# A change to a kernel

A Trainium2 kernel in raw Bass. Each change is traced through the code before it is run; then its result is given, and at the end why.

## The inputs

From the reference program:

~~~python
D_MODEL = 1024
BATCH = 1
SEQ = 128
DEPTH = 2
DEC_BATCH = 1
DEC_SEQ = 256
PAST_LEN = 128
F32 = jnp.float32
GRID_W = 64
N_HEADS = 8
N_KV_HEADS = 2
GQA_GROUP = N_HEADS // N_KV_HEADS
HEAD_DIM = 128
ATTN_W = N_HEADS * HEAD_DIM
KV_W = N_KV_HEADS * HEAD_DIM
WINDOW = 128
Q_BLOCK = 128
BAND = Q_BLOCK + 2 * WINDOW
ROPE_BASE = 10000.0
ROPE_PAIRS_PER_AXIS = HEAD_DIM // 4
D_RNN = 1024
LRU_BLOCKS = 16
LRU_BW = D_RNN // LRU_BLOCKS
LRU_C = 8.0
CONV_W = 4
CONV_LEFT = 2
N_EXPERTS = 16
N_GROUPS = 4
EXPERTS_PER_GROUP = N_EXPERTS // N_GROUPS
TOP_K = 2
D_EXPERT = 512
N_ADA = 6
EPS = 1e-6
IN_SPLITS = [ATTN_W, ATTN_W + KV_W, ATTN_W + 2 * KV_W, ATTN_W + 2 * KV_W + D_RNN,
             ATTN_W + 2 * KV_W + 2 * D_RNN, ATTN_W + 2 * KV_W + 2 * D_RNN + D_MODEL]
IN_COLS = ATTN_W + 2 * KV_W + 2 * D_RNN + 2 * D_MODEL
kernel_name = "hybrid_dit_prefix_swa_rglru_moe_step"
~~~

The reference program's inputs, by name, type and shape:

~~~text
x_prompt: float32 [1, 128, 1024]
x_sample: float32 [1, 256, 1024]
cache_k: float32 [1, 2, 128, 2, 128]
cache_v: float32 [1, 2, 128, 2, 128]
state_h: float32 [1, 2, 2, 1024]
c: float32 [1, 1024]
c_ctx: float32 [1024]
norm1_g: float32 [2, 1024]
norm2_g: float32 [2, 1024]
w_ada: float32 [2, 1024, 6144]
b_ada: float32 [2, 6144]
w_in: float32 [2, 1024, 5632]
conv_w: float32 [2, 4, 1024]
conv_b: float32 [2, 1024]
lru_wa: float32 [2, 2, 16, 64, 64]
lru_ba: float32 [2, 2, 1024]
lru_wx: float32 [2, 2, 16, 64, 64]
lru_bx: float32 [2, 2, 1024]
lru_lambda: float32 [2, 2, 1024]
attn_sink: float32 [2, 8]
w_attn_proj: float32 [2, 1024, 1024]
w_rnn_proj: float32 [2, 1024, 1024]
w_out: float32 [2, 1024, 1024]
router_w: float32 [1024, 16]
router_b: float32 [16]
w_gate_up: float32 [2, 16, 1024, 1024]
w_down: float32 [2, 16, 512, 1024]
final_norm_g: float32 [1024]
~~~

## The kernel

This version passes the check below. Parts that the changes do not touch are left out, as marked.

~~~python
import math
from contextlib import ExitStack
import numpy as np
import concourse.bass as bass
from concourse import mybir
F32 = mybir.dt.float32
F32R = mybir.dt.float32r
BF16 = mybir.dt.bfloat16
U32 = mybir.dt.uint32
I32 = mybir.dt.int32
ALU = mybir.AluOpType
ACT = mybir.ActivationFunctionType
AX = mybir.AxisListType
P = 128
D = 1024
KT = D // P
DEPTH = 2
CTX, LAT = 128, 256
T = CTX + LAT
TT = T // P
HEADS, KVH, HD = 8, 2, 128
GRP = HEADS // KVH
SCALE = HD ** -0.5
LATK = LAT + P
NADA = 6
NE, NG, EG = 16, 4, 4
DE = 512
EPS = 1e-6
# ... lines 29 to 34 stand in the diff
MORE = (2 * T - 1) // CAP
BLOCKS = NE + MORE
EVEN = BLOCKS + BLOCKS % 2
SEG = 3
CW = CTX + SEG + LAT
# ... lines 40 to 45 left out
ADA_FIRST = range(4)
# ... lines 47 to 63 left out
SPOTS = 8
# ... lines 65 to 68 left out
def chunk_slots():
    last, slot_uses, spot_uses, out = [-1] * SPOTS, [0] * SLOTS, [0] * SPOTS, []
# ... lines 71 to 83 left out
SPLIT = [(kind, n) for kind in ("q", "xr", "gr", "ap", "rp", "wo") for n in range(KT)]
SPLIT_AT = {t: n for n, t in enumerate(SPLIT)}
# ... lines 86 to 89 left out
UNITS = [(h, b) for h in range(HEADS) for b in range(3)]
# ... lines 91 to 93 left out
def gemm_order():
    o = [(0, "ada", c) for c in ADA_START]
    for l in range(DEPTH):
# ... lines 97 to 112 left out
                o += [(l, "gate_a", i - KT), (l, "gate_x", i - KT)]
        for kind in ("ap", "rp", "wo"):
            for n in range(KT):
# ... lines 116 to 124 stand in the diff
    o += [(l, "kc", 0) for l in range(DEPTH)]
    for l in range(DEPTH):
        o += [(l, "mod", c) for c in range(4, 8)]
        for i in range(len(UNITS)):
            o.append((l, "pt", i))
            if i in (3, 7):
# ... lines 131 to 140 stand in the diff
def build(nc, x_prompt, x_sample, cache_k, cache_v, state_h, c, c_ctx, norm1_g, norm2_g, w_ada, b_ada,
          w_in, conv_w, conv_b, lru_wa, lru_ba, lru_wx, lru_bx, lru_lambda, attn_sink, w_attn_proj,
          w_rnn_proj, w_out, router_w, router_b, w_gate_up, w_down, final_norm_g,
          consts, y_prompt, y_sample, new_k, new_v, new_h):
    ctx = ExitStack()
    with ctx:
        sb_at = {}
        def sb(name, shape, dt=F32):
            sb_at[name] = nc.sbuf_base, shape
            return ctx.enter_context(nc.sbuf_tensor(name, shape, dt))
        def sb_r(name):
            base, shape = sb_at[name]
            return nc.alloc_sbuf_tensor_at(name + "_r", shape, F32R, offset=-(-base // 32) * 32)
        sems = {}
        def S(name):
            if name not in sems:
                sems[name] = ctx.enter_context(nc.semaphore(name))
            return sems[name]
        ring = sb("ring", [P, SLOTS, KT * CHUNK])
        xT = sb("xT", [P, KT, T])
        hT = sb("hT", [P, KT, T])
# ... lines 162 to 169 left out
        xc = sb("xc", [P, KT, CW])
# ... lines 171 to 175 left out
        ident, rotm, cosT, sinT = con[:, 0:128], con[:, 128:256], con[:, 256:512], con[:, 512:768]
        mask = [con[:, 768:896], con[:, 896:1024]]
        before = con[:, 1024:1152]
# ... lines 179 to 185 left out
        sel_e = con[:, 1193 + BLOCKS + CAP:1193 + BLOCKS + CAP + NE]
        ones = sb("ones", [P, P])
# ... lines 188 to 191 left out
        modT = sb("modT", [P, 48, 2])
        modA = sb("modA", [P, 4, KT, 2])
# ... lines 194 to 199 left out
        rs = hyb[:, 0:T]
        pr = sb("pr", [P, 2, LATK])
        pt = sb("pt", [P, 2, LATK])
        smx = sb("smx", [P, 2, 8])
        tmp = sb("tmp", [P, 7, CW])
# ... lines 205 to 210 left out
        rw = sb("rw", [P, KT, 32])
        rt = pt[:, :, :].rearrange("p i n -> p (i n)")[:, 0:14 * TT * NE].rearrange("p (i t e) -> p i t e", i=14, t=TT)
        rt4 = sb("rt4", [P, 10, TT * NG])
        rt1 = sb("rt1", [P, 4, TT])
# ... lines 215 to 220 stand in the diff
        gates = sb("gates", [P, 2, TT])
        posu = sb("posu", [P, 2, TT], U32)
        nrt = sb("nrt", [P, 4])
        nri = sb("nri", [1, 1 + MORE], I32)
        ids = sb("ids", [P, BLOCKS], U32)
# ... lines 226 to 228 left out
        grf = gr[:, :, :].rearrange("p k t -> p (k t)")
        gaf = ga[:, :, :].rearrange("p k t -> p (k t)")
        gbf = gb[:, :, :].rearrange("p k t -> p (k t)")
# ... lines 232 to 248 left out
        def place(name, after, past=0, dt=F32):
            base = -(-sb_at[after][0] // 32) * 32 + past
# ... lines 251 to 268 left out
        y_rows = gbf
        gain_row = nc.alloc_sbuf_tensor_at("gain_row", [P, D], F32, offset=-(-sb_at["kT"][0] // 32) * 32)
        row_sums = [rt4[:, i, 0:TT] for i in range(5)]
        vrow = gaf[:, 0:DEPTH * 2 * P].rearrange("p (l i n) -> p l i n", l=DEPTH, i=2)
# ... lines 273 to 281 stand in the diff
        G, TB, SB, OB = banks[0:3], banks[3:5], banks[5:7], banks[7]
# ... lines 283 to 288 stand in the diff
            return G[G_AT[g] % 3]
        def g_free(g):
            return S(f"gbank_read{G_AT[g] % 3}")
        def g_read(eng, g):
            eng.wait_ge(g_free(g), G_AT[g] // 3 + 1)
        def t_ready(eng, g):
            eng.wait_ge(S("tran_done"), T_AT[g] + 1)
            return TB[T_AT[g] % 2]
        def t_free(g):
            return S(f"tbank_read{T_AT[g] % 2}")
        def t_read(eng, g):
            eng.wait_ge(t_free(g), T_AT[g] // 2 + 1)
        def split_no(l, kind, n):
            return l * len(SPLIT) + SPLIT_AT[kind, n]
        def w_high_part(kind, n):
            at = SPLIT_AT[kind, n]
            return w_parts[at % PAIRS_OF_PARTS][0] if at < EARLY else late_high[at % LATE_HIGHS]
        def w_low_part(l, kind, n):
            at = SPLIT_AT[kind, n]
# ... lines 308 to 351 left out
        STREAM = [slice(0, CTX), slice(CTX, T)]
# ... lines 353 to 406 left out
        def _(pe):
            def g_take(g):
                n = G_AT[g]
                if n >= 3:
                    pe.wait_ge(S(f"gbank_read{n % 3}"), n // 3)
                return G[n % 3]
# ... lines 413 to 417 left out
            def run_on(bank, times, width=512):
                for _ in range(times):
                    pe.matmul(bank[:, 0:width], ident, con[:, 256:256 + width], start=True, stop=True)
# ... lines 421 to 442 left out
            def modulation(l, cc):
                s = weights(l, f"ada{cc}")
                bank = g_take((l, "ada", cc))
                for k in range(KT):
                    g = 32 * (k % 4)
                    mm = pe.matmul(bank[g:g + 32, :], cpad[:, k, :], slot_kn(s)[:, k, :],
                                   start=(k < 4), stop=(k >= 4), tile_position=(0, g))
                mm.then_inc(S("gemm_done"), 1)
            def mod_sum(l, cc):
                g_read(pe, (l, "ada", cc))
                bank = t_take((l, "mod", cc))
                for j in range(4):
                    mm = pe.matmul(bank[:, 2 * j:2 * j + 2], adap[:, cc % 2, j * P:(j + 1) * P], sumsel,
                                   start=(j == 0), stop=(j == 3), skip_group_check=True)
                mm.then_inc(S("tran_done"), 1)
# ... lines 458 to 486 left out
            def vectors_turned(l):
# ... lines 488 to 490 left out
                pe.transpose(bank[:, 128:192], vrow[0:64, l, 1, :], ident[0:64, 0:64]).then_inc(S("tran_done"), 1)
# ... lines 492 to 499 left out
            for l in range(DEPTH):
                bank = t_take((l, "kc", 0))
                for g in range(KVH):
                    mm = pe.transpose(bank[:, g * P:(g + 1) * P], kcache[:, l, g * P:(g + 1) * P], ident)
                mm.then_inc(S("tran_done"), 1)
            for l in range(DEPTH):
                sq_base = TT + l * 2 * KT
# ... lines 507 to 514 stand in the diff
                    pe.wait_ge(S("scaled_a"), l * KT)
                    for g in range(KVH):
                        product((l, "k", g), s, g, lambda k: xc[:, k, 0:T + 2], width=T + 2)
# ... lines 518 to 525 left out
                mm.then_inc(S("gemm_done"), 1)
# ... lines 527 to 591 left out
                for i in range(3 * KT):
# ... lines 593 to 605 left out
                    if i >= KT:
# ... lines 607 to 610 left out
                        for which, name in ((0, "gate_a"), (1, "gate_x")):
                            bank = g_take((l, name, n))
                            pe.matmul(bank[:, 0:CW], gatew[:, which, n % 2, :], xc[:, j, :],
                                      start=True, stop=True).then_inc(S("gemm_done"), 1)
# ... lines 615 to 620 stand in the diff
                    for n in range(KT):
                        if n == 0 and name == "rp":
                            pe.wait_ge(S("rnn_ready"), (l + 1) * KT)
                        if n == 0 and name == "wo":
                            pe.wait_ge(S("merged_ready"), (l + 1) * KT)
# ... lines 626 to 667 stand in the diff
                    for i in range(min(t + 1, TT)):
                        lhs = before_b if i == t else ones_b
# ... lines 670 to 676 stand in the diff
                    mm = pe.matmul(bank[0:CAP, 0:EVEN], hot_c[:, i, :], hot_b[:, i, :], start=(i == 0), stop=(i == 5))
                mm.then_inc(S("tran_done"), 1)
# ... lines 679 to 719 left out
                def xturn(e):
                    n = l * NE + e
# ... lines 722 to 728 stand in the diff
                def gu(e):
# ... lines 730 to 736 stand in the diff
                        split_piece(f"gu{e}", G, by_k(xgT_high, KT), by_k(xgT_low, KT), q, 4,
                                    (S("xgT_low"), n + 1))
                def dn(e):
# ... lines 740 to 746 left out
                def aturn(e):
                    n = l * NE + e
                    pe.wait_ge(S("act_ready"), n + 1)
# ... lines 750 to 756 stand in the diff
                    gu(e)
                    if e + 1 < NE:
# ... lines 759 to 840 left out
        def _(ac):
            chain = [0]
            def link(ins):
                chain[0] += 1
                ins.then_inc(S("act_chain"), 1)
                ac.wait_ge(S("act_chain"), chain[0])
# ... lines 847 to 870 left out
            def ada_copy(l, cc):
                bank = g_ready(ac, (l, "ada", cc))
                n = l * 12 + cc
                if n >= 2:
                    m = n - 2
                    ac.wait_ge(S("tran_done"), T_AT[(m // 12, "mod", m % 12)] + 1)
                ac.activation(adap[:, cc % 2, :], bank[:, :], ACT.Copy).then_inc(g_free((l, "ada", cc)), 1)
# ... lines 878 to 885 left out
            ac.activation(sp[:, 1, :, :], sp[:, 0, :, :], ACT.Exp, scale=-1.0).then_inc(S("lam_exp"), 1)
            for l in range(DEPTH):
                def high_part(at):
# ... lines 889 to 891 left out
                    if at >= EARLY + LATE_HIGHS:
                        ac.wait_ge(S("gemm_done"), G_AT[(l, *SPLIT[at - LATE_HIGHS])] + 1)
                    elif at > EARLY:
                        ac.wait_ge(S("gemm_done"), G_AT[(l, "gb", KT - 1)] + 1)
                    elif PAIRS_OF_PARTS <= at < EARLY:
                        ac.wait_ge(S("gemm_done"), G_AT[(l, *SPLIT[at - PAIRS_OF_PARTS])] + 1)
                    elif l == 0:
# ... lines 899 to 916 stand in the diff
                    bank = g_ready(ac, g)
                    ac.activation(dst, bank[:, 0:width], ACT.Copy).then_inc(g_free(g), 1)
# ... lines 919 to 947 left out
                def exps(u):
# ... lines 949 to 955 left out
                    ac.activation(pr[:, u % 2, 0:w], SB[u % 2][:, 0:w], ACT.Exp, bias=smx[:, u % 2, 1:2],
                                  scale=SCALE, accum_out=smx[:, u % 2, 2:3])
# ... lines 958 to 1001 left out
                for i in range(3 * KT):
# ... lines 1003 to 1021 left out
                    else:
# ... lines 1023 to 1025 left out
                        ac.activation(dst[:, j, :], bank[:, 0:T], ACT.Tanh, scale=0.5).then_inc(g_free(g), 1)
# ... lines 1027 to 1031 left out
                    if i >= 1:
                        att_copy(i - 1)
                att_copy(23)
# ... lines 1035 to 1066 stand in the diff
                bank = t_ready(ac, (l, "state", 0))
                if l:
                    ac.wait_ge(S("state_stored"), 16 * l)
                ac.activation(hrow[:, :], bank[0:16, 0:P], ACT.Copy).then_inc(t_free((l, "state", 0)), 1)
                t_read(ac, (l, "state", 0))
                ac.dma_start(new_h[0, l].rearrange("d (k p) -> (d k) p", p=P), hrow[:, :]).then_inc(S("state_stored"), 16)
                def piece_high(name, q):
                    p = PIECE_AT[(l, f"{name}.{q}")]
                    u, use, _ = CHUNK_SLOT[CHUNK_AT[(l, f"{name}.{q}")]]
                    ac.wait_ge(S(f"piece_loaded{u}"), 16 * (use + 1))
                    if p >= HIGHS:
                        ac.wait_ge(S("piece_used"), p - HIGHS + 1)
                    ac.activation(highs[p % HIGHS], spots[u], ACT.Copy).then_inc(S("piece_high"), 1)
# ... lines 1080 to 1093 left out
                def copy_y(e):
                    n = l * NE + e
                    ac.wait_ge(S("piece_used"), PIECE_AT[(l, f"dn{e}.1")] + 1)
                    if n >= 2:
                        ac.wait_ge(S(f"y_stored{e % 2}"), 16 * (l * SENT // 2 + e // 2))
                    ac.activation(yo[e % 2].rearrange("p (i n) -> p i n", i=2), SB_pair, ACT.Copy).then_inc(S("y_copied"), 1)
                def store_y(e):
                    n = l * NE + e
                    ac.wait_ge(S("y_copied"), n + 1)
                    ac.dma_start(yd[e * CAP:(e + 1) * CAP, :], yo[e % 2][0:CAP, :]).then_inc(S(f"y_stored{e % 2}"), 16)
                def hold_y(i):
                    e = SENT + i
                    ac.wait_ge(S("piece_used"), PIECE_AT[(l, f"dn{e}.1")] + 1)
                    ac.wait_ge(S(f"y_stored{e % 2}"), 16 * (l + 1) * SENT // 2)
                    ac.activation(held_high[i].rearrange("p (i n) -> p i n", i=2), (SB_pair, G_pair)[i], ACT.Copy,
                                  scale=slot_gate[:, e:e + 1]).then_inc(S("y_copied"), 1)
# ... lines 1110 to 1117 stand in the diff
                        copy_act(e - 1)
                    if e < NE - 1:
                        piece_high(f"gu{e}", 3)
# ... lines 1121 to 1147 left out
                def one_more(b):
                    with ac.If(more > b):
                        ac.wait_ge(S(f"x_pe{l}"), b * 5 + 1)
                        for i in range(2):
                            ins = ac.activation(xgT[:, i * 4:(i + 1) * 4, 0:CAP],
# ... lines 1153 to 1199 left out
        def _(ve):
            chain = [0]
            def link(ins):
                chain[0] += 1
                ins.then_inc(S("dve_chain"), 1)
                ve.wait_ge(S("dve_chain"), chain[0])
                return ins
# ... lines 1207 to 1262 left out
            def mod_add(l, cc):
                bank = t_ready(ve, (l, "mod", cc))
                b = v_ada(l, cc * 4, cc * 4 + 4)
                pair = bank[:, 0:8].rearrange("p (j s) -> p j s", s=2)
                ve.tensor_tensor(modT[:, cc * 4:cc * 4 + 4, 0], pair[:, :, 0], b, ALU.add)
                ve.tensor_tensor(modT[:, cc * 4:cc * 4 + 4, 1], pair[:, :, 1], b, ALU.add)\
                    .then_inc(t_free((l, "mod", cc)), 1)
                kk = 4 * (cc % 2)
                m = modT[:, cc * 4:cc * 4 + 4, :]
                if cc // 2 in (1, 4):
                    t_read(ve, (l, "mod", cc))
                    g0 = 88 if cc // 2 == 1 else 96
                    g = vec[:, l, 0, g0 + kk:g0 + kk + 4]
                    for st in range(2):
                        link(ve.scalar_tensor_tensor(modA[:, cc // 8, kk:kk + 4, st], m[:, :, st], 1.0, g, ALU.add, ALU.mult))
                elif cc // 2 == 2:
                    t_read(ve, (l, "mod", cc))
                    link(ve.tensor_scalar(modA[:, 2, kk:kk + 4, :], m, 0.5, None, ALU.mult))
# ... lines 1281 to 1300 stand in the diff
                    mod_add(0, 1)
                    mod_add(0, 3)
                    ve.nop().then_inc(S("first_mods"), 1)
# ... lines 1304 to 1318 left out
                def key_out(g):
# ... lines 1320 to 1322 left out
                    for st in range(2):
                        ins = ve.tensor_scalar(kT[:, g, STREAM[st]], kT[:, g, STREAM[st]], shift_k[:, g, st:st + 1], None, ALU.add)
                        if st == 0:
                            link(ins)
                    ins.then_inc(g_free((l, "k", g)), 1)
# ... lines 1328 to 1335 stand in the diff
                    low_part(at)
                def rope(kind, i):
                    bank = g_ready(ve, (l, kind, i))
                    x = (kT if kind == "krot" else qT)[:, i, CTX:T]
                    turned = tmp[:, 6, 0:LAT]
                    ve.tensor_tensor(turned, bank[:, 0:LAT], sinT, ALU.mult).then_inc(g_free((l, kind, i)), 1)
# ... lines 1342 to 1344 left out
                    ve.nop().then_inc(S("rope_done"), 1)
                def conv(j):
# ... lines 1347 to 1349 left out
                    for i in range(1, 4):
                        ins = ve.scalar_tensor_tensor(xc[:, j, :], x[:, i:i + CW], v_conv(l, i, j), xc[:, j, :], ALU.mult, ALU.add)
# ... lines 1352 to 1461 left out
                for n in range(KT):
# ... lines 1463 to 1465 left out
                    ve.scalar_tensor_tensor(ga[:, n, :], ga[:, n, :], 1.0, bank[:, 0:T], ALU.add, ALU.mult)\
                        .then_inc(g_free((l, "ap", n)), 1)
                for n in range(KT):
# ... lines 1469 to 1471 left out
                    ve.scalar_tensor_tensor(gb[:, n, :], gb[:, n, :], 1.0, bank[:, 0:T], ALU.add, ALU.mult)\
                        .then_inc(g_free((l, "rp", n)), 1)
                    g_read(ve, (l, "rp", n))
                    link(ve.tensor_tensor(ga[:, n, :], ga[:, n, :], gb[:, n, :], ALU.add))
# ... lines 1476 to 1481 stand in the diff
                    bank = g_ready(ve, (l, "wo", n))
                    for st in range(2):
                        ins = ve.scalar_tensor_tensor(xT[:, n, STREAM[st]], bank[:, STREAM[st]], modA[:, 2, n, st:st + 1],
                                                      xT[:, n, STREAM[st]], ALU.mult, ALU.add)
                    ins.then_inc(g_free((l, "wo", n)), 1)
                    g_read(ve, (l, "wo", n))
# ... lines 1488 to 1498 stand in the diff
                link(ve.tensor_scalar(R(0), R(0), 1.0, None, ALU.add))
                link(ve.reciprocal(R(1), R(0)))
                link(ve.tensor_tensor(R(2), R(1), bc_e(rb[:, :]), ALU.add))
                quad = rt[:, 2, :, :].rearrange("p t (g i) -> p (t g) i", i=EG)
# ... lines 1503 to 1537 left out
                p2 = lambda i: rt2[:, i, :, :]
# ... lines 1539 to 1562 left out
                for k in range(2, T // CAP):
                    ins = ve.scalar_tensor_tensor(over, rank, float(CAP * k), over_, ALU.is_ge, ALU.add)
# ... lines 1565 to 1586 left out
                for pick in range(2):
                    ts = slice(pick * TT, (pick + 1) * TT)
                    ins = ve.tensor_tensor(hot_b[:, ts, :], same_b[:, ts, :], tok_of, ALU.mult)
                ins.then_inc(S("hot_ready"), 1)
# ... lines 1591 to 1600 stand in the diff
                        link(ve.tensor_scalar(e_tmp[0:1, :], e_upto[0:1, :], float(b), None, ALU.is_le))
                        link(ve.tensor_reduce(nrt[0:1, 0:1], e_tmp[0:1, :], AX.X, ALU.add))
                        link(ve.tensor_scalar(nri[0:1, 1 + b:2 + b], nrt[0:1, 0:1], float(NE - 1), None, ALU.min))
                    ve.nop().then_inc(S("blocks_known"), 1)
                def tokens_of(i, block):
                    for t in range(TT):
                        ins = ve.tensor_scalar(id_of[:, t, i:i + 1], ids_f[:, block:block + 1], float(-t * P), None, ALU.add)
                    return ins
                def choose(i, dst):
                    for t in range(TT):
# ... lines 1611 to 1621 stand in the diff
                        ins = choose(i, select[i])
                    ins.then_inc(S("selected"), 1)
                def piece_low(name, q):
                    p = PIECE_AT[(l, f"{name}.{q}")]
                    u = CHUNK_SLOT[CHUNK_AT[(l, f"{name}.{q}")]][0]
                    ve.wait_ge(S("piece_high"), p + 1)
# ... lines 1628 to 1688 left out
                def one_more(b):
                    with ve.If(more > b):
# ... lines 1691 to 1702 left out
                        for g in range(KT):
                            ins = add_group(g)
# ... lines 1705 to 1717 left out
                ve.tensor_scalar(row_sums[2], row_sums[0], 1.0 / D, EPS, ALU.mult, ALU.add).then_inc(S("first_half"), 1)
                ve.wait_ge(S("gain_loaded"), 16)
                for t in range(TT):
                    ve.wait_ge(S("final_rms"), t + 1)
                    link(ve.reciprocal(row_sums[4][:, t:t + 1], row_sums[3][:, t:t + 1]))
                    for half in range(2):
                        n = 2 * t + half
                        ve.scalar_tensor_tensor(y_rows[:, n * 512:(n + 1) * 512], row_banks[half][t][:, :],
                                                row_sums[4][:, t:t + 1], gain_row[:, half * 512:(half + 1) * 512],
                                                ALU.mult, ALU.mult).then_inc(S(("y_out_a", "y_out_b")[half]), 1)
        @block.gpsimd
        def _(po):
# ... lines 1730 to 1744 stand in the diff
                        q = m - 2
                        po.wait_ge(S("gemm_done"), G_AT[(q // 16, "gate_x", q % 16)] + 1)
                    for which, w in enumerate((lru_wa, lru_wx)):
# ... lines 1748 to 1759 stand in the diff
                        po.wait_ge(S("x_turned"), n - 1)
                    gather(xg[e % 2][0:CAP, :], ids[0:CAP, e:e + 1], S(f"row_gathered{e % 2}"))
                for b in range(2):
                    po.wait_ge(S(f"y_stored{b}"), 16 * (l + 1) * SENT // 2)
                po.wait_ge(S("places_known"), l + 1)
# ... lines 1765 to 1772 stand in the diff
                    with po.If(more > b):
                        if b == 0:
                            po.wait_ge(S("piece_used"), (l + 1) * len(PIECES) // DEPTH)
                        else:
                            po.wait_ge(S(f"x_added{l}"), b)
# ... lines 1778 to 1783 left out
                if l + 1 < DEPTH:
                    po.wait_ge(S("first_mods"), 2 * l + 4)
                    po.wait_ge(S("group_added"), l * KT + 1)
# ... lines 1787 to 1795 left out
def shape_constants():
    ident = np.eye(P, dtype=np.float32)
    rot = np.zeros((P, P), np.float32)
    half = HD // 2
# ... lines 1800 to 1807 left out
    m0 = np.where(j <= i, 0.0, -BIG)
    m1 = np.where(j >= i, 0.0, -BIG)
    before = (i < j).astype(np.float32)
# ... lines 1811 to 1819 stand in the diff
def kernel(**inputs):
    import concourse.bacc as _bacc
# ... lines 1822 to 1824 left out
    for name in _INS:
        a = np.ascontiguousarray(inputs[name])
        arrays[f"in_{name}"] = a
        args.append(nc.dram_tensor(f"in_{name}", a.shape, mybir.dt.from_np(a.dtype), kind="ExternalInput").ap())
    a = shape_constants()
    arrays["shape_constants"] = a
    args.append(nc.dram_tensor("shape_constants", a.shape, F32, kind="ExternalInput").ap())
    for i, shape in enumerate(_OUTS):
        args.append(nc.dram_tensor(f"out_{i}", shape, F32, kind="ExternalOutput").ap())
# ... lines 1834 to 1836 left out
~~~

## The check

Each version is built for the chip and then run in the instruction-level simulator with its race detector on. The run must end, and the outputs must be finite and agree with the reference within bounds. A version can fail by a data race, a semaphore race, a deadlock, NaN or inf, wrong values, a read of memory that it has not written, or a refusal by the build. The simulator fills memory that was never written with NaN and refuses most reads of bytes that still belong to an earlier tile.

## Change 1, to the kernel above

~~~diff
--- before.py
+++ after.py
@@ -29,6 +29,7 @@
 CHUNK = 512
 SLOTS = 3
 CAP = 128
+NOWHERE = 512
 HELD = 2
 LAG = 3
 SENT = NE - HELD
@@ -116,9 +117,9 @@
                 o.append((l, kind, n))
                 if (kind, n) in ADA_AFTER and ADA_AFTER[kind, n][0] + l < DEPTH:
                     o.append((l + ADA_AFTER[kind, n][0], "ada", ADA_AFTER[kind, n][1]))
+        o.append((l, "logits", 0))
         if l + 1 < DEPTH:
             o += [(l + 1, "ada", c) for c in (2, 3)]
-        o.append((l, "logits", 0))
     return o
 def tran_order():
     o = [(0, "vec", 0)] + [(0, "mod", c) for c in ADA_START] + [(l, "vec", 0) for l in range(1, DEPTH)]
@@ -131,10 +132,12 @@
                 o.append((l, "mod", 8 + i // 4))
         o += [(l, "mod", 10), (l, "mod", 11)]
         if l + 1 < DEPTH:
-            o += [(l + 1, "mod", c) for c in ADA_FIRST]
+            o += [(l + 1, "mod", c) for c in ADA_FIRST[0:2]]
         o += [(l, "h2", i) for i in range(2 * TT)]
         o += [(l, "state", 0), (l, "rank", 0)]
         o += [(l, "ids", 0)]
+        if l + 1 < DEPTH:
+            o += [(l + 1, "mod", c) for c in ADA_FIRST[2:4]]
     return o
 G_AT = {g: n for n, g in enumerate(gemm_order())}
 T_AT = {g: n for n, g in enumerate(tran_order())}
@@ -215,6 +218,7 @@
         rt2 = sb("rt2", [P, 9, 2, TT])
         ids_f = sb("ids_f", [P, BLOCKS])
         shift_k = sb("shift_k", [P, KVH, 2])
+        rstd_c = sb("rstd_c", [P, TT])
         slot_gate = sb("slot_gate", [P, EVEN])
         id_of = sb("id_of", [P, TT, HELD])
         lpart = tmp[:, 3, 0:T]
@@ -273,9 +277,12 @@
         kcache = gaf[:, 512:512 + DEPTH * 256].rearrange("p (l n) -> p l n", l=DEPTH)
         hot_c = gbf_r[:, 0:6 * CAP].rearrange("p (i c) -> p i c", i=6)
         hot_b = gbf_r[:, 768:768 + 6 * EVEN].rearrange("p (i b) -> p i b", i=6)
-        same_b = tmp[:, 0, 0:6 * EVEN].rearrange("p (i b) -> p i b", i=6)
+        same_b = tmp[:, 4, 0:6 * EVEN].rearrange("p (i b) -> p i b", i=6)
         hot_f = hot_c.bitcast(F32)
-        gate_b = tmp[:, 1, 0:6 * EVEN].rearrange("p (i b) -> p i b", i=6)
+        shift_row = gbf[0:1, 1024:3072].rearrange("a (s n) -> a s n", s=2)
+        bias_part, bias_row = pr[:, 1, 0:2], pr[0:1, 0, 0:2 * NE]
+        shift_turned = pr[0:KT, 0, P:3 * P].rearrange("k (s p) -> k s p", s=2)
+        gate_b = tmp[:, 5, 0:6 * EVEN].rearrange("p (i b) -> p i b", i=6)
         all_banks = ctx.enter_context(nc.psum_tensor("bank", [P, 8, 512], F32))
         banks = [all_banks[:, i, :] for i in range(8)]
         G_pair, TB_pair, SB_pair = all_banks[:, 0:2, :], all_banks[:, 3:5, :], all_banks[:, 5:7, :]
@@ -283,6 +290,7 @@
         sum_banks = [OB, TB[0], TB[1], G[2], SB[0], SB[1], G[0], G[1]]
         row_banks = [sum_banks[0:3], sum_banks[3:6]]
         h2d = nc.dram_tensor("h2_rows", (T, D), F32, kind="Internal").ap()
+        shift_d = nc.dram_tensor("shift_rows", (DEPTH, 2, D), F32, kind="Internal").ap()
         yd = nc.dram_tensor("expert_rows", (SENT * CAP, D), F32, kind="Internal").ap()
         def g_ready(eng, g):
             eng.wait_ge(S("gemm_done"), G_AT[g] + 1)
@@ -507,8 +515,8 @@
                 def h_all(k):
                     return hT[:, k, :]
                 def h_ready(k):
-                    pe.wait_ge(S("h_ready_p"), 2 * l * KT + k + 1)
-                    pe.wait_ge(S("h_ready_a"), 2 * l * KT + k + 1)
+                    pe.wait_ge(S("h_ready_p"), l * KT + k + 1)
+                    pe.wait_ge(S("h_ready_a"), l * KT + k + 1)
                 s = weights(l, "kv")
                 if l:
                     pe.wait_ge(S("scaled_p"), l * KT)
@@ -615,6 +623,22 @@
                     if i >= 1:
                         attend(i - 1)
                 attend(3 * KT - 1)
+                def shift_logits():
+                    pe.wait_ge(S("exp_done"), (l + 1) * len(UNITS))
+                    t_read(pe, (l, "mod", 7))
+                    for k in range(KT):
+                        g = 32 * (k % 4)
+                        mm = pe.matmul(SB[0][g:g + 32, 0:2], rw[:, k, :], modT[:, 24 + k, :],
+                                       start=(k < 4), stop=(k >= 4), tile_position=(0, g))
+                    for st in range(2):
+                        mm = pe.transpose(SB[0][0:KT, (st + 1) * P:(st + 2) * P], modT[:, 24:32, st], ident)
+                    mm.then_inc(S("shift_logits"), 1)
+                def bias_turned():
+                    pe.wait_ge(S("bias_part"), l + 1)
+                    for st in range(2):
+                        mm = pe.matmul(SB[0][0:1, 16 + st * NE:16 + (st + 1) * NE], bias_part[:, st:st + 1], sel_e,
+                                       start=True, stop=True, skip_group_check=True)
+                    mm.then_inc(S("bias_turned"), 1)
                 pe.wait_ge(S("att_split"), (l + 1) * HEADS)
                 for name, high, low in (("ap", parts_r[:, 0], parts_r[:, 1]), ("rp", qT_r, gr_r),
                                         ("wo", parts_r[:, 0], parts_r[:, 1])):
@@ -626,42 +650,50 @@
                         split_product(l, name, n, high, low)
                         if n and name == "wo":
                             square_sum(gr, n - 1, slice(0, T), sq_base + n)
+                        if (name, n) == ("rp", 0):
+                            shift_logits()
+                        if (name, n) == ("rp", 3):
+                            bias_turned()
                         for plan, do in ((ADA_SUM_AFTER, mod_sum), (ADA_AFTER, modulation)):
                             if (name, n) in plan and plan[name, n][0] + l < DEPTH:
                                 do(l + plan[name, n][0], plan[name, n][1])
+                logits = g_take((l, "logits", 0))
+                def raw_logits(k):
+                    pe.wait_ge(S("router_p"), l * KT + k + 1)
+                    pe.wait_ge(S("router_a"), l * KT + k + 1)
+                    g = 32 * (k % 4)
+                    return pe.matmul(logits[g:g + 32, 0:T], rw[:, k, :], xc[:, k, 0:T],
+                                     start=(k < 4), stop=(k >= 4), tile_position=(0, g))
+                for k in range(KT - 1):
+                    raw_logits(k)
                 square_sum(gr, KT - 1, slice(0, T), sq_base + KT).then_inc(S("ss_done"), 1)
-                if l + 1 < DEPTH:
-                    modulation(l + 1, 2)
-                    modulation(l + 1, 3)
-                    mod_sum(l + 1, 2)
-                    mod_sum(l + 1, 3)
-                else:
-                    run_on(SB[1], 5)
-                bank = g_take((l, "logits", 0))
-                for k in range(KT):
-                    pe.wait_ge(S("h_ready_p"), (2 * l + 1) * KT + k + 1)
-                    pe.wait_ge(S("h_ready_a"), (2 * l + 1) * KT + k + 1)
-                    g = 32 * (k % 4)
-                    mm = pe.matmul(bank[g:g + 32, 0:T], rw[:, k, :], hT[:, k, :],
-                                   start=(k < 4), stop=(k >= 4), tile_position=(0, g))
-                mm.then_inc(S("gemm_done"), 1)
-                def h2_rows(i):
+                raw_logits(KT - 1).then_inc(S("gemm_done"), 1)
+                pe.wait_ge(S("rms_ready"), 2 * l + 2)
+                for t in range(TT):
+                    mm = pe.matmul(SB[1][:, t:t + 1], rs[0:1, t * P:(t + 1) * P], ones[0:1, 0:1],
+                                   start=True, stop=True, skip_group_check=True)
+                mm.then_inc(S("rms_turned"), 1)
+                g_read(pe, (l, "logits", 0))
+                pe.wait_ge(S("bias_known"), l + 1)
+                for t in range(TT):
+                    st = 0 if t == 0 else 1
+                    out = SB[0][:, t * NE:(t + 1) * NE]
+                    pe.matmul(out, lpart[:, t * P:(t + 1) * P], sel_e, start=True, stop=False, skip_group_check=True)
+                    mm = pe.matmul(out, rs[0:1, t * P:(t + 1) * P], bias_row[:, st * NE:(st + 1) * NE],
+                                   start=False, stop=True, skip_group_check=True)
+                mm.then_inc(S("logits_turned"), 1)
+                pe.wait_ge(S("shift_back"), 16 * (l + 1))
+                for i in range(2 * TT):
+                    t, half = divmod(i, 2)
                     bank = t_take((l, "h2", i))
                     for k in range(4):
-                        mm = pe.transpose(bank[:, k * P:(k + 1) * P], hT[:, i % 2 * 4 + k, i // 2 * P:(i // 2 + 1) * P], ident)
-                    mm.then_inc(S("tran_done"), 1)
-                h2_rows(0)
-                pe.wait_ge(S("logits_copied"), l + 1)
-                for t in range(TT):
-                    mm = pe.matmul(OB[:, t * NE:(t + 1) * NE], lpart[:, t * P:(t + 1) * P], sel_e,
-                                   start=True, stop=True, skip_group_check=True)
-                mm.then_inc(S("logits_turned"), 1)
-                for i in range(1, 2 * TT):
-                    h2_rows(i)
+                        pe.matmul(bank[:, k * P:(k + 1) * P], xc[:, half * 4 + k, t * P:(t + 1) * P], ident,
+                                  is_transpose=True, start=(k == 0), stop=False, skip_group_check=True)
+                    pe.matmul(bank[:, :], rs[0:1, t * P:(t + 1) * P], shift_row[:, min(t, 1), half * 512:(half + 1) * 512],
+                              start=False, stop=True, skip_group_check=True).then_inc(S("tran_done"), 1)
                 bank = t_take((l, "state", 0))
                 pe.wait_ge(S("hlast_ready"), (l + 1) * 16)
                 pe.transpose(bank[0:16, 0:P], hlast[:, :], ident).then_inc(S("tran_done"), 1)
-                run_on(SB[1], 2, T)
                 bank = t_take((l, "rank", 0))
                 pe.wait_ge(S("picked"), l + 1)
                 for t in range(TT + 1):
@@ -670,7 +702,11 @@
                         mm = pe.matmul(bank[:, t * NE:(t + 1) * NE], lhs, picks_b[:, i, :],
                                        start=(i == 0), stop=(i == min(t, TT - 1)), skip_group_check=True)
                 mm.then_inc(S("tran_done"), 1)
-                run_on(SB[1], 4)
+                if l + 1 < DEPTH:
+                    modulation(l + 1, 2)
+                    modulation(l + 1, 3)
+                else:
+                    run_on(SB[1], 4)
                 bank = t_take((l, "ids", 0))
                 pe.wait_ge(S("hot_ready"), l + 1)
                 for i in range(6):
@@ -722,7 +758,8 @@
                     pe.wait_ge(S(f"row_gathered{e % 2}"), 16 * (l * NE // 2 + e // 2 + 1))
                     if e == 0:
                         for b in range(2):
-                            pe.wait_ge(S(f"tbank_read{b}"), len(range(b, T_AT[(l, "ids", 0)] + 1, 2)))
+                            last = T_AT[(l + 1, "mod", 3) if l + 1 < DEPTH else (l, "ids", 0)]
+                            pe.wait_ge(S(f"tbank_read{b}"), len(range(b, last + 1, 2)))
                     else:
                         pe.wait_ge(S("xgT_low"), n)
                     turn_rows(e, xg[e % 2], S("x_turned"), TB)
@@ -730,7 +767,7 @@
                     n = l * NE + e
                     pe.wait_ge(S("xgT_high"), n + 1)
                     if e == 0:
-                        done = G_AT[(l, "logits", 0)]
+                        done = G_AT[(l + 1, "ada", 3) if l + 1 < DEPTH else (l, "logits", 0)]
                         for b in range(2):
                             pe.wait_ge(S(f"gbank_read{b}"), len(range(b, done + 1, 3)))
                     for q in range(4):
@@ -750,7 +787,10 @@
                     for k in range(4):
                         mm = pe.transpose(OB[:, k * CAP:(k + 1) * CAP], act[0:CAP, k * P:(k + 1) * P], ident[0:CAP, 0:CAP])
                     mm.then_inc(S("act_turned"), 1)
-                run_on(SB[1], 3)
+                if l + 1 < DEPTH:
+                    mod_sum(l + 1, 2)
+                    mod_sum(l + 1, 3)
+                run_on(SB[1], 2)
                 xturn(0)
                 run_on(SB[1], 1)
                 for e in range(NE):
@@ -899,18 +939,16 @@
                         ac.wait_ge(S("tran_done"), T_AT[(DEPTH - 1, "kc", 0)] + 1)
                     ac.activation(w_high_part(kind, n), slot_kn(s)[:, :, n % 4 * P:(n % 4 + 1) * P], ACT.Copy)\
                         .then_inc(S("w_high"), 1)
-                def modulated(which):
-                    base = (2 * l + which) * KT
+                def modulated():
                     for k in range(KT):
-                        if which == 0 and k % 4 == 0:
+                        if k % 4 == 0:
                             ac.wait_ge(S("first_mods"), 2 * l + k // 4 + 1)
-                        ac.wait_ge(S("xn_ready"), base + k + 1)
+                        ac.wait_ge(S("xn_ready"), l * KT + k + 1)
                         ac.activation(hT[:, k, CTX:T], hT[:, k, CTX:T], ACT.Identity,
-                                      bias=modT[:, which * 24 + k, 1:2], scale=modA[:, which, k, 1:2])\
-                            .then_inc(S("h_ready_a"), 1)
+                                      bias=modT[:, k, 1:2], scale=modA[:, 0, k, 1:2]).then_inc(S("h_ready_a"), 1)
                 if l:
                     rms(2 * l)
-                modulated(0)
+                modulated()
                 for at in range(AHEAD):
                     high_part(at)
                 def copy_out(g, dst, width):
@@ -1035,32 +1073,39 @@
                 high_part(EARLY + 1)
                 lru_tables(15)
                 lru_root(15)
+                def scaled(k):
+                    g_read(ac, (l, "wo", k))
+                    ac.activation(xc[:, k, CTX:T], xT[:, k, CTX:T], ACT.Copy, scale=modA[:, 1, k, 1:2])\
+                        .then_inc(S("router_a"), 1)
                 for at in range(EARLY, len(SPLIT)):
                     if at + AHEAD < len(SPLIT):
                         high_part(at + AHEAD)
+                    if SPLIT[at] == ("rp", 6):
+                        ac.wait_ge(S("shift_copied"), l + 1)
+                        ac.dma_start(shift_d[l].rearrange("s (k p) -> k s p", p=P), shift_turned).then_inc(S("shift_out"), 16)
+                    if SPLIT[at] == ("wo", 4):
+                        ac.wait_ge(S("merged_ready"), (l + 1) * KT)
+                        ac.wait_ge(S("shift_out"), 16 * (l + 1))
+                        ac.dma_start(shift_row, shift_d[l].rearrange("(a s) n -> a s n", a=1)).then_inc(S("shift_back"), 16)
+                    if SPLIT[at][0] == "wo" and SPLIT[at][1]:
+                        scaled(SPLIT[at][1] - 1)
                     ahead, cc = ADA_AFTER.get(SPLIT[at], (DEPTH, 0))
                     if l + ahead < DEPTH:
                         ada_copy(l + ahead, cc)
+                scaled(KT - 1)
                 rms(2 * l + 1)
                 ac.activation(smx[:, 0, 7:8], ones[:, 0:1], ACT.Exp)
-                if l + 1 < DEPTH:
-                    ada_copy(l + 1, 2)
-                    ada_copy(l + 1, 3)
-                modulated(1)
-                bank = g_ready(ac, (l, "logits", 0))
-                ac.activation(lpart, bank[:, 0:T], ACT.Copy).then_inc(g_free((l, "logits", 0)), 1)
-                g_read(ac, (l, "logits", 0))
-                ac.nop().then_inc(S("logits_copied"), 1)
+                ac.wait_ge(S("rstd_known"), l + 1)
+                ac.wait_ge(S("logits_turned"), l + 1)
+                for t in range(TT):
+                    ins = ac.activation(rt[:, 0, t, :], SB[0][:, t * NE:(t + 1) * NE], ACT.Exp, scale=rstd_c[:, t:t + 1])
+                ins.then_inc(S("logits_exp"), 1)
                 for t in range(TT):
                     for i in range(2):
                         g = (l, "h2", t * 2 + i)
                         bank = t_ready(ac, g)
-                        ac.activation(grf[:, t * 1024 + i * 512:t * 1024 + (i + 1) * 512], bank[:, :], ACT.Copy)\
-                            .then_inc(t_free(g), 1)
-                        if t == 0 and i == 0:
-                            ac.wait_ge(S("logits_turned"), l + 1)
-                            ac.activation(rt[:, 0, :, :].rearrange("p t e -> p (t e)"), OB[:, 0:TT * NE], ACT.Exp, scale=-1.0)\
-                                .then_inc(S("logits_exp"), 1)
+                        ac.activation(grf[:, t * 1024 + i * 512:t * 1024 + (i + 1) * 512], bank[:, :], ACT.Copy,
+                                      scale=rstd_c[:, t:t + 1]).then_inc(t_free(g), 1)
                     for i in range(2):
                         t_read(ac, (l, "h2", t * 2 + i))
                     ac.dma_start(h2d[t * P:(t + 1) * P, :], grf[:, t * 1024:(t + 1) * 1024]).then_inc(S("h2_stored"), 16)
@@ -1110,8 +1155,12 @@
                 def scale_rows(t):
                     ac.wait_ge(S(f"back{t}"), 32 * (l + 1))
                     ac.activation(yg[t][0], yg[t][0], ACT.Copy, scale=gates[:, 0, t:t + 1]).then_inc(S("rows_scaled"), 1)
-                for q in range(3):
-                    piece_high("gu0", q)
+                piece_high("gu0", 0)
+                if l + 1 < DEPTH:
+                    ada_copy(l + 1, 2)
+                    ada_copy(l + 1, 3)
+                piece_high("gu0", 1)
+                piece_high("gu0", 2)
                 copy_x(0)
                 for e in range(NE):
                     if e >= 1:
@@ -1281,20 +1330,14 @@
                 elif cc // 2 == 5:
                     t_read(ve, (l, "mod", cc))
                     link(ve.tensor_copy(modA[:, 3, kk:kk + 4, :], m))
-            norms = [0]
-            def rstd():
-                norms[0] += 1
-                ve.wait_ge(S("rms_ready"), norms[0])
-                link(ve.reciprocal(rs, rs))
             for l in range(DEPTH):
-                def normed():
-                    rstd()
-                    for k in range(KT):
-                        ve.tensor_tensor(hT[:, k, :], xT[:, k, :], rs, ALU.mult).then_inc(S("xn_ready"), 1)
                 if l == 0:
                     small_vectors(0)
                     mod_add(0, 0)
-                normed()
+                ve.wait_ge(S("rms_ready"), 2 * l + 1)
+                link(ve.reciprocal(rs, rs))
+                for k in range(KT):
+                    ve.tensor_tensor(hT[:, k, :], xT[:, k, :], rs, ALU.mult).then_inc(S("xn_ready"), 1)
                 if l == 0:
                     mod_add(0, 2)
                     ve.nop().then_inc(S("first_mods"), 1)
@@ -1328,8 +1371,8 @@
                 for i in range(2):
                     if l:
                         key_out(i)
-                    ve.wait_ge(S("h_ready_p"), 2 * l * KT + 4 * i + 4)
-                    ve.wait_ge(S("h_ready_a"), 2 * l * KT + 4 * i + 4)
+                    ve.wait_ge(S("h_ready_p"), l * KT + 4 * i + 4)
+                    ve.wait_ge(S("h_ready_a"), l * KT + 4 * i + 4)
                     ks = slice(4 * i, 4 * i + 4)
                     halves(parts_r[:, 0, ks, :], parts_r[:, 1, ks, :], hT[:, ks, :]).then_inc(S("h_split"), 1)
                 for at in range(AHEAD):
@@ -1476,6 +1519,14 @@
                     halves(parts_r[:, 0, n, :], parts_r[:, 1, n, :], ga[:, n, :]).then_inc(S("merged_ready"), 1)
                     if n in (1, 5):
                         mod_add(l, 10 + n // 4)
+                    if n == 2:
+                        ve.wait_ge(S("shift_logits"), l + 1)
+                        ve.tensor_copy(shift_turned, SB[0][0:KT, P:3 * P].rearrange("k (s p) -> k s p", s=2))\
+                            .then_inc(S("shift_copied"), 1)
+                        ve.tensor_copy(bias_part, SB[0][:, 0:2]).then_inc(S("bias_part"), 1)
+                    if n == 5:
+                        ve.wait_ge(S("bias_turned"), l + 1)
+                        ve.tensor_copy(bias_row, SB[0][0:1, 16:16 + 2 * NE]).then_inc(S("bias_known"), 1)
                 for n in range(KT):
                     if n + AHEAD < KT:
                         low_part(EARLY + 2 * KT + n + AHEAD)
@@ -1488,11 +1539,10 @@
                     ve.tensor_tensor(gr[:, n, :], xT[:, n, :], xT[:, n, :], ALU.mult).then_inc(S("sq_ready"), 1)
                     if n in (1, 5) and l + 1 < DEPTH:
                         mod_add(l + 1, n // 4)
-                normed()
-                if l + 1 < DEPTH:
-                    mod_add(l + 1, 2)
-                    mod_add(l + 1, 3)
-                    ve.nop().then_inc(S("first_mods"), 2)
+                bank = g_ready(ve, (l, "logits", 0))
+                ve.tensor_copy(lpart, bank[:, 0:T]).then_inc(g_free((l, "logits", 0)), 1)
+                ve.wait_ge(S("rms_turned"), l + 1)
+                ve.reciprocal(rstd_c[:, :], SB[1][:, 0:TT]).then_inc(S("rstd_known"), 1)
                 ve.wait_ge(S("logits_exp"), l + 1)
                 R = lambda i: rt[:, i, :, :]
                 bc_e = lambda v: v.rearrange("p (a e) -> p a e", a=1).broadcast_to([P, TT, NE])
@@ -1591,10 +1641,15 @@
                 gate_of = gates[:, :, :].rearrange("p a (t c) -> p (a t) c", c=1).broadcast_to([P, 2 * TT, EVEN])
                 ve.tensor_tensor(gate_b, same_b, gate_of, ALU.mult).then_inc(S("gates_placed"), 1)
                 bank = t_ready(ve, (l, "ids", 0))
-                ve.tensor_copy(ids[0:CAP, :], bank[0:CAP, 0:BLOCKS]).then_inc(S("ids_known"), 1)
-                ve.tensor_copy(ids_f[0:CAP, :], bank[0:CAP, 0:BLOCKS]).then_inc(t_free((l, "ids", 0)), 1)
+                ve.tensor_scalar(ids[0:CAP, :], bank[0:CAP, 0:BLOCKS], float(NOWHERE), None, ALU.add).then_inc(S("ids_known"), 1)
+                ve.tensor_scalar(ids_f[0:CAP, :], bank[0:CAP, 0:BLOCKS], float(NOWHERE), None, ALU.add)\
+                    .then_inc(t_free((l, "ids", 0)), 1)
                 ve.wait_ge(S("gates_turned"), l + 1)
                 ve.tensor_copy(slot_gate[:, :], OB[:, 0:EVEN]).then_inc(S("slot_gates"), 1)
+                if l + 1 < DEPTH:
+                    mod_add(l + 1, 2)
+                    mod_add(l + 1, 3)
+                    ve.nop().then_inc(S("first_mods"), 2)
                 def count_more():
                     link(ve.tensor_copy(nri[0:1, 0:1], e_upto[0:1, NE - 1:NE]))
                     for b in range(MORE):
@@ -1611,11 +1666,10 @@
                         ins = ve.tensor_scalar(dst[:, t * P:(t + 1) * P], num_c, id_of[:, t, i:i + 1], None, ALU.is_equal)
                     return ins
                 def places_of_rows():
-                    keep, place_f = p2(2), p2(3)
+                    keep = p2(2)
                     link(ve.tensor_scalar(keep, blk, float(SENT), None, ALU.is_lt))
                     ve.tensor_tensor(gates[:, :, :], gates[:, :, :], keep, ALU.mult)
-                    link(ve.scalar_tensor_tensor(place_f, blk, float(CAP), row, ALU.mult, ALU.add))
-                    link(ve.scalar_tensor_tensor(posu[:, :, :], place_f, 1.0, keep, ALU.mult, ALU.mult))
+                    link(ve.scalar_tensor_tensor(posu[:, :, :], blk, float(CAP), row, ALU.mult, ALU.add))
                     ve.nop().then_inc(S("places_known"), 1)
                     for i in range(HELD):
                         link(tokens_of(i, SENT + i))
@@ -1730,15 +1784,12 @@
             po.memset(gatew[:, :, :, :], 0.0).then_inc(S("gatew_zero"), 1)
             po.wait_ge(S("gatew_zero"), 1)
             for l in range(DEPTH):
-                def modulated(which):
-                    base = (2 * l + which) * KT
-                    for k in range(KT):
-                        if which == 0 and k % 4 == 0:
-                            po.wait_ge(S("first_mods"), 2 * l + k // 4 + 1)
-                        po.wait_ge(S("xn_ready"), base + k + 1)
-                        po.tensor_scalar(hT[:, k, 0:CTX], hT[:, k, 0:CTX], modA[:, which, k, 0:1],
-                                         modT[:, which * 24 + k, 0:1], ALU.mult, ALU.add).then_inc(S("h_ready_p"), 1)
-                modulated(0)
+                for k in range(KT):
+                    if k % 4 == 0:
+                        po.wait_ge(S("first_mods"), 2 * l + k // 4 + 1)
+                    po.wait_ge(S("xn_ready"), l * KT + k + 1)
+                    po.tensor_scalar(hT[:, k, 0:CTX], hT[:, k, 0:CTX], modA[:, 0, k, 0:1],
+                                     modT[:, k, 0:1], ALU.mult, ALU.add).then_inc(S("h_ready_p"), 1)
                 for n, (d, j) in enumerate(PAIRS):
                     m = l * 16 + n
                     if m >= 2:
@@ -1748,12 +1799,16 @@
                         for half in range(2):
                             po.dma_start(gatew[half * 64:half * 64 + 64, which, n % 2, half * 64:half * 64 + 64],
                                          w[l, d, 2 * j + half]).then_inc(S(f"gatew_loaded{n % 2}"), 16)
-                modulated(1)
+                for k in range(KT):
+                    g_read(po, (l, "wo", k))
+                    po.tensor_scalar(xc[:, k, 0:CTX], xT[:, k, 0:CTX], modA[:, 1, k, 0:1], None, ALU.mult)\
+                        .then_inc(S("router_p"), 1)
                 po.wait_ge(S("ids_known"), l + 1)
                 po.wait_ge(S("h2_stored"), (l + 1) * TT * 16)
                 def gather(dst, idx, sem):
                     po.indirect_dma_start(out=dst, out_offset=None, in_=h2d[:, :],
-                                          in_offset=bass.IndirectOffsetOnAxis(ap=idx, axis=0)).then_inc(sem, 16)
+                                          in_offset=bass.IndirectOffsetOnAxis(ap=idx, axis=0),
+                                          bounds_check=T - 1, oob_is_err=False).then_inc(sem, 16)
                 for e in range(NE):
                     n = l * NE + e
                     if e >= 2:
@@ -1765,8 +1820,8 @@
                 for t in range(TT):
                     for pick in range(2):
                         po.indirect_dma_start(out=yg[t][pick], out_offset=None, in_=yd[:, :],
-                                              in_offset=bass.IndirectOffsetOnAxis(ap=posu[:, pick, t:t + 1], axis=0))\
-                            .then_inc(S(f"back{t}"), 16)
+                                              in_offset=bass.IndirectOffsetOnAxis(ap=posu[:, pick, t:t + 1], axis=0),
+                                              bounds_check=SENT * CAP - 1, oob_is_err=False).then_inc(S(f"back{t}"), 16)
                 po.wait_ge(S("blocks_known"), l + 1)
                 more = po.value_load(nri[0:1, 0:1], min_val=0, max_val=MORE)
                 def one_more(b):
@@ -1811,9 +1866,9 @@
     sumsel = np.zeros((P, 2))
     sumsel[0::32, 0] = 1
     sumsel[1::32, 1] = 1
-    sel_e = np.concatenate([np.eye(32, NE)] * 4, 0)
+    sel_e = -np.concatenate([np.eye(32, NE)] * 4, 0)
     row = lambda v: np.tile(np.asarray(v, np.float32)[None, :], (P, 1))
-    tok = np.arange(T).reshape(TT, P).T
+    tok = np.arange(T).reshape(TT, P).T - NOWHERE
     parts = [ident, rot, np.cos(ang), np.sin(ang), m0, m1, before, sumsel, row(NE - np.arange(NE)),
              row(NG - np.arange(NG)), tok, row(np.arange(NE)), row(np.arange(BLOCKS)), row(np.arange(CAP)), sel_e]
     return np.concatenate([np.asarray(p, np.float32) for p in parts], 1)
~~~

### Trace

1. Hunks in order.
 - Constants: `NOWHERE = 512` added.
 - Order tables: `logits` moves ahead of `ada` 2, 3 of the next layer. `mod` 2, 3 move behind `ids`.
 - Buffers: `rstd_c` is new. `same_b`, `gate_b` move to `tmp` rows 4, 5. `shift_row` lies in `gbf`; `bias_part`, `bias_row`, `shift_turned` lie in `pr`; `shift_d` is in DRAM.
 - PE: `h_ready` counts are per layer. `shift_logits`, `bias_turned` use SB[0]. Logits come from raw scaled `xc`, with rms in SB[1]. `h2` accumulates a shift row. Modulation 2, 3 move late, with new waits in `xturn` and `gu`.
 - ACT: `scaled`, two shift DMAs, exp from SB[0], rows scaled by `rstd_c`, `ada_copy` moved.
 - DVE: norm2 is gone. Copies out of SB[0], `lpart`, `rstd_c` and ids with +512 are new. `posu` is unmasked.
 - Pool: `xc` prompt half, bounds checks.
 - Constants array: `sel_e` negated, `tok` minus 512.

2. Does the algebra still give the logits? `xc` holds xT·modA[1]. `lpart` against -sel_e gives the negated raw logit. `rs` now stays un-reciprocated, so it is the rms, and rms × `bias_row` (also negative through `sel_e`) is added. Exp has scale 1/rms, giving exp(-(raw/rms + bias)). The old code used `scale=-1.0` with a positive `sel_e`. The two agree. For `h2`, (xc + rms·shift)/rms equals the modulated norm.

3. PSUM bits in `h2`. Transpose k=0 has start true and clears the bank's bits; k=1..3 have start false and land on clear columns. The shift matmul then uses start false over 512 columns. It adds only if the transposes set bits. The Trainium skill's PSUM page says a bf16 or fp8 transpose did not, but an fp32 one did. `xc`, `ident` and the bank are F32, so the add happens. The operand order is data stationary, identity moving, as `out = in.T @ identity` asks.

4. Logits in SB[0]: for each t, start true then start false on the same 16 columns, back to back. t=1 clears the bank's bits but not the finished data of t=0. This is correct. `shift_logits` sets start for k=0..3 in four different quadrants and adds k=4..7 before the transposes clear any bit, so that sum is whole too.

5. SB[0] between engines. PE enters after `exp_done` reaches 24(l+1). The increments of `exp_done` are in lines left out. DVE at n=2 waits `shift_logits` and copies rows 0..7 and columns 0:2. PE writes 16:48 only after `bias_part`, the later of the two in a FIFO engine. DVE at n=5 waits `bias_turned`; PE writes the logits only after `bias_known`. ACT reads after `logits_turned`. Every handover of the bank has a wait. SB[1]: `rms_turned` to DVE; the next PE write is `run_on` after `picked`, which in DVE order lies behind `rstd_known`. That closes as well.

6. Is there a cycle among PE, DVE and ACT in rp/wo? PE after rp 3 waits `bias_part`, set by DVE at n=2 after consuming rp 2, already issued. DVE at n=5 waits `bias_turned`, issued before rp 4. ACT at rp 6 waits `shift_copied` (n=2); at wo 4 it waits `merged_ready`, which needs rp 7, whose high part is issued ahead. In `wo` n, ACT runs `high_part(at + AHEAD)` before `scaled(n-1)`, and `scaled` needs only DVE's read of wo n-1. No cycle appears in the printed lines.

7. Order tables. PE closes gemm events as wo..., logits, ada 2, ada 3: `raw_logits(KT - 1)` increments before the two modulations, matching `gemm_order`. Transposes: h2 0..5, state, rank, ids, then mod 2 and 3 before `xturn(0)`, matching `tran_order`. ACT's `ada_copy(l+1,2)` waits mod 0, long done. DVE's `mod_add` 2 and 3 follow `slot_gates`, and PE's `mod_sum` waits only on `ada_copy`, which sits behind `piece_high("gu0", 0)`. `first_mods` goes 2 then 4, and layer 1 asks for 3, 4. Pool's `2 * l + 4` is 4. `xturn` waits for mod 3's bank, and `gu` for ada 3's in G[0] and G[1].

8. `pr` reuse. Its last attention readers are PE instructions before `shift_logits`, and DVE writes after that semaphore. The next layer's exps on ACT come after ACT itself waited `shift_out` and `logits_turned`. Bytes: `shift_turned` is columns 128:384 of a 384 row, `bias_row` 0:32, and `bias_part` is in the other half. No overlap.

9. `shift_row` is `gbf` 1024:3072; `hot_c` and `hot_b` end at 768 + 6·22 = 900. The DMA back waits `merged_ready` 8(l+1), after the last read of `gb`, and `shift_out` for the DRAM bytes. The DMA page's rule, wait for the full count before a dependent DMA, is kept. PE waits `shift_back`. The shapes [8,2,128] and [1,2,1024] match both views.

10. `xc` as the new source. Gate matmuls precede `wo` on PE, and `g_read` of wo k orders Pool and ACT after DVE's update of xT. PE waits `router_p` and `router_a` for every k. Could a buffer aliased to `xc` be filled before `h2` ends, such as a weight spot? Those placements are left out, so this stays open. The same holds for `hyb`, where `rs` must live until `h2`, and for rows 4 and 5 of `tmp`.

11. Indices. A filled slot sums to tok-512, then +512 restores it; an empty one gives 512 > 383 and is skipped. Magnitudes reach 512 and need nine significant bits, as 383 did. `choose` compares with 0..127 and 512 - 256 = 256 never matches, so held selection has zero rows.

12. Skipped rows keep old bytes. In `xg` they fill unused slots; a transpose moves each to its own slot column, and matmuls keep slots apart. Their gate is 0 and no token reads their row of `yd`. In `yg`, picks of blocks ≥ SENT go out of range and `gates * keep` multiplies old bytes by 0. Both are harmless if those bytes are finite. Is the memory written before layer 0? `xg` and `yg` are placed in lines left out, apparently over arrays already in use, so NaN there cannot be excluded.

13. Operands. Pool touches only SBUF. DVE reads one PSUM tensor per instruction. [P,1] scalars feed ACT scale. `rs[0:1]` with `ones[0:1, 0:1]` has K=1. All are legal.

14. Weighing. No certain fault appears. The riskiest printed access is the shift matmul adding onto transposed data, closed by the F32 transposes setting bits and by `shift_back`. The remaining risks are skipped gather rows over never-written bytes (NaN or a refused read) and an early filler of `xc`, neither shown. The forecast is a pass.

Verdict before the run: it passes the check (chance of passing: 66 in 100).

### Result

The version passed the check. It also gave the right result on a Trainium2 chip.

## Why change 1 passed

A near version failed with a data race:

~~~text
PsumBankConflict: PSUM bank conflict (core 0): PE WRITE(bank) and the earlier DVE READ(bank) both use PSUM bank 3, partitions 0-31, and nothing orders them: the earlier instruction is DVE instruction #670 and engine PE is only synchronized with DVE instructions through #663.
Prior Instruction I-13603 : DVE TensorTensor out=[dt.float32@modT_set+25:[[96, 128], [2, 4]]] in=[dt.float32@bank_set+1537:[[4096, 128], [2, 4]], dt.float32@vec_set+268:[[512, 128], [1, 4]]] op=AluOpType.add  update:S[tbank_read0]++1
[cut]
~~~

From that version to this one:

~~~diff
--- before.py
+++ after.py
@@ -759,5 +759,6 @@
                     if e == 0:
                         for b in range(2):
-                            pe.wait_ge(S(f"tbank_read{b}"), len(range(b, T_AT[(l, "ids", 0)] + 1, 2)))
+                            last = T_AT[(l + 1, "mod", 3) if l + 1 < DEPTH else (l, "ids", 0)]
+                            pe.wait_ge(S(f"tbank_read{b}"), len(range(b, last + 1, 2)))
                     else:
                         pe.wait_ge(S("xgT_low"), n)
@@ -767,5 +768,5 @@
                     pe.wait_ge(S("xgT_high"), n + 1)
                     if e == 0:
-                        done = G_AT[(l, "logits", 0)]
+                        done = G_AT[(l + 1, "ada", 3) if l + 1 < DEPTH else (l, "logits", 0)]
                         for b in range(2):
                             pe.wait_ge(S(f"gbank_read{b}"), len(range(b, done + 1, 3)))
~~~

The move puts `mod` 2 and 3 of the next layer after `ids`, so the last reads of TB[0] and TB[1] before the experts are no longer those of `ids` and `rank`. PE then reuses both banks in `xturn(0)`.

In `tran_order`, `(l + 1, "mod", 3)` stands two places after `ids`, in the same bank. A count that stops at `ids` is met while DVE still reads `mod` 3.

The near version stopped there. Its message names DVE #670, a TensorTensor reading bank 3, TB[0], with `update:S[tbank_read0]++1`. Its output `modT_set+25` in steps of two is column 12, stream 1, which is `mod_add` for cc = 3. PE was synchronized only through #663. The PE instruction is not named; it is likely the first `turn_rows`.

`last = T_AT[(l + 1, "mod", 3) if l + 1 < DEPTH else (l, "ids", 0)]` raises the count to cover that read. In the passing kernel before the change, `ids` itself came last, so the old count sufficed.

The longer `gbank_read` count in `gu` is already implied: `mod_sum` runs `g_read(pe, (l, "ada", cc))` for both. The rule, from the message and the PSUM page, is that two engines' accesses to one bank and quadrant must be ordered.

The trace in hindsight. The forecast was right. Step 7 decided it with "`xturn` waits for mod 3's bank", though step 14 ranked the `h2` shift matmul as the riskier access.

Step 7 has one false phrase: "PE's `mod_sum` waits only on `ada_copy`". `mod_sum` also calls `t_take((l, "mod", cc))`; its body is left out, and the bank before `mod` 3 held `ids`, which DVE reads.

Steps 10 and 12 rested on left-out placements, and step 12's "apparently over arrays already in use" was a guess. The pass shows no early filler of `xc` and no NaN from skipped gather rows in this run, and the chip's result was right too.

To carry over. When a change appends users of a rotating set of PSUM banks, recompute every wait that hands those banks to code outside the rotation, using the new last reader of each bank.
